# A change to a kernel

A Trainium2 kernel in Tile. Each change is traced through the code before it is run; then its result is given, and at the end why.

## The inputs

From the reference program:

~~~python
D_MODEL = 1024
BATCH = 1
SEQ = 256
DEPTH = 2
N_MIXERS = 2
N_EVEN = (DEPTH + 1) // 2
N_ODD = DEPTH // 2
MLA_HEADS = 16
QK_NOPE = 64
QK_ROPE = 32
V_DIM = 64
Q_LORA = 384
KV_LORA = 256
MLA_IN = Q_LORA + KV_LORA + QK_ROPE
ROPE_THETA = 10000.0
Q_BLOCK = 128
NEG_INF = -1e30
S5_GROUP = 16
S5_GROUPS = D_MODEL // S5_GROUP
S5_STATE = 64
DT_MIN = 0.001
DT_MAX = 0.1
D_FF = 2816
N_EXPERTS = 8
TOP_K = 2
D_FF_EXPERT = 3584
EPS = 1e-6
kernel_name = "hybrid_mla_s5_moe_trunk"
~~~

## The kernel

This version passes the check below. Parts that the changes do not touch are left out, as marked.

~~~python
import math
from contextlib import ExitStack, nullcontext
import numpy as np
import concourse.bass as bass
import concourse.tile as tile
from concourse import mybir
from concourse._compat import with_exitstack
F32 = mybir.dt.float32
F32R = mybir.dt.float32r
BF16 = mybir.dt.bfloat16
I32 = mybir.dt.int32
AF = mybir.ActivationFunctionType
ALU = mybir.AluOpType
AX = mybir.AxisListType
PSUM = bass.MemoryType.PSUM
P = 128
D = 1024
KB = D // P
TOK = 256
TB = TOK // P
EPS = 1e-6
HEADS = 16
NPAIR = HEADS // 2
QL, KVL, PE = 384, 256, 32
SCALE = 1.0 / math.sqrt(96.0)
DFF = 2816
NFB = DFF // P
CH = 8
NCK = TOK // CH
UNIT = 2048
PRI = 0
STEPS = 1
SIDE = 0
ORDER = "S0 X-1 Z1 T-2 A-1 G2 U-1 P0 Q0 H2"
MANP = ""
REACH = 3
STOP0 = "ffn"
STOP1 = "s5"
GATE = 0
NPRE = 1
# ... lines 41 to 44 left out
KEEP = ("M0", "M1", "M2", "M3", "E", "F")
PF = "S1:M0 S3:M1 S5:M2"
YB = 1
XM = 1
NL = 1
KP = 5
QP = 0
RG = 3
KE = 1
VK = 1
WT = 4
LG = 4
OQ = 0
SQ = 3
DE = 0
DT = 3
DB = 5
DG = 0
M0 = 7
KVT = 2
WOF = "000000420"
SG = 16
NQ = 3
XE = "vector"
HOLD = 1
PROL = "0:T0 1:T1 2:A0 2:X0"
AQ = "spspspsp"
KBUF = 3
MANUAL = 0
RING, RING2, LOOK = 4, 4, 2
LOOK2 = 3
NE = 8
FF = 3584
CHUNKS = [[256] + [512] * 6 + [256]] + [[512] * 7] * 7
NUNIT = FF * 3 // 256
MAGIC = 12582912.0
# ... lines 81 to 87 left out
SAFE_PI = 3.1415925
C_ID, C_TRI, C_IOTA, C_INVF, C_E8, C_SGN = 0, 128, 256, 384, 400, 408
C_N = 410
G_MIX0, G_FFN0, G_MIX1, G_FFN1, G_Q, G_KV, G_D = 0, 8, 16, 24, 32, 35, 37
G_N = 45
class Trunk:
    def __init__(self, ctx, tc, a, out):
        self.tc, self.nc, self.a, self.out = tc, tc.nc, a, out
        pool = lambda name, **k: ctx.enter_context(tc.tile_pool(name=name, **k))
        self.const = pool("const", bufs=1)
        self.small = pool("small", bufs=2)
        self.rings = [(pool("ring", bufs=RING), "w")] * RING
        self.nunit, self.lo_gate = 0, None
        self.plan()
        self.sps, self.nsp = [pool("sp", bufs=LOOK + 1)] * (LOOK + 1), 0
        self.look = LOOK
        self.act = pool("act", bufs=1)
        self.tmp = pool("tmp", bufs=2)
        self.ps = pool("ps", bufs=1, space=PSUM)
    def acc(self, name="acc"):
        return self.ps.tile([P, 512], F32, tag="acc", name=name, bufs=4)
    def gu(self, shape=(P, 512), name="gu"):
        return self.ps.tile(list(shape), F32, tag="gu", name=name, bufs=2)
    def tp(self, shape=(P, 512), name="tp"):
        return self.ps.tile(list(shape), F32, tag="tp", name=name, bufs=2)
    def plan(self):
        a = self.a
        P_ = self.parts = []
        self.marks = {}
        uid = 0
        def unit(src, *parts):
            nonlocal uid
            uid += 1
            return [(uid, src, c0, c1) for c0, c1 in parts]
# ... lines 122 to 163 left out
    def early(self, tag):
        u, src, _, _ = self.parts[self.marks["moe"] + 2 * self.nearly]
        self.nearly += 1
        t = self.keep.tile([P, UNIT], F32, tag=tag, name="w")
        self.nc.sync.dma_start(t, src)
        self.units[u] = t
    def fetch(self):
        while self.seen < min(self.cap, self.ahead + self.reach):
            u, src, c0, c1 = self.parts[self.seen]
            if u not in self.units:
                k = max(p[3] for p in self.parts[self.seen:self.seen + 8] if p[0] == u)
                q, tag = self.rings[self.nunit % len(self.rings)]
                t = q.tile([P, UNIT], F32, tag=tag, name="w")
                self.nunit += 1
                self.nc.sync.dma_start(t[:, :k], src)
                self.units[u] = t
            self.seen += 1
    def split(self):
        nc = self.nc
        while self.ahead < min(len(self.parts), self.stop) and self.ahead <= self.pos + self.look:
            self.fetch()
            u, src, c0, c1 = self.parts[self.ahead]
            w = self.units[u]
            sp = self.sps[self.nsp % len(self.sps)]
            self.nsp += 1
            hi = sp.tile([P, 1024], F32R, tag="whi", name="whi")
            lo = sp.tile([P, 1024], F32R, tag="wlo", name="wlo")
            k = c1 - c0
            nc.scalar.copy(hi[:, :k], w[:, c0:c1])
            with self.behind(self.lo_gate):
                self.lo_dve = nc.vector.tensor_sub(lo[:, :k], w[:, c0:c1], hi[:, :k].bitcast(F32))
            self.queue[self.ahead] = hi, lo
            self.ahead += 1
    def upto(self, key=None):
        self.stop = self.marks[key] + (NPRE2 if key == "s5" else 0) if key else len(self.parts)
        self.split()
    def part(self, n=1):
        self.split()
        self.pos += n
        got = [self.queue.pop(self.pos - n + i) for i in range(n)]
        return got if n > 1 else got[0]
    def mm3(self, out, lh, ll, rh, rl, first, last):
        mm = self.nc.tensor.matmul
        mm(out, lhsT=lh, rhs=rh, start=first, stop=False)
        mm(out, lhsT=lh, rhs=rl, start=False, stop=False)
        mm(out, lhsT=ll, rhs=rh, start=False, stop=last)
    def rsqrt(self, ss, name):
        v, n = self.nc.vector, ss.shape[1]
        t = lambda k: self.small.tile([P, n], F32, tag=f"rq{k}{n}", name=f"{name}{k}")
# ... lines 213 to 229 left out
    def behind(self, *ins):
        st = ExitStack()
        for i in ins:
            if i is not None:
                st.enter_context(self.tc.issue_after(getattr(i, "ins", i)))
        return st
# ... lines 236 to 253 left out
    def xT(self, name):
        hi = self.act.tile([P, KB, TOK], F32R, tag="xh", name=name + "h")
        lo = self.act.tile([P, KB, TOK], F32R, tag="xl", name=name + "l")
        return hi, lo
    def rms(self, h, name, late=None):
        nc, v = self.nc, self.nc.vector
        ss = self.small.tile([P, TB, 2], F32, tag="ssr", name=name + "ss")
        jk = self.tmp.tile([P, D], F32, tag="xn", name=name + "jk")
        for tb in range(TB):
            for i in range(2):
                s = slice(i * 512, (i + 1) * 512)
                src = h[tb] if isinstance(h, list) else h[:, tb, :]
                with self.behind(late if tb == TB - 1 and i else None):
                    nc.scalar.activation(jk[:, s], src[:, s], AF.Square, scale=1.0 / math.sqrt(D), accum_out=ss[:, tb, i:i + 1])
        return self.rsqrt(ss, name)
    def raw_T(self, h, g, name):
        src = h if isinstance(h, list) else [h[:, tb, :] for tb in range(TB)]
        hi, lo = self.xT(name)
        with self.tc.high_priority(offset=PRI):
            self.to_T([[src[tb][:, i * P:(i + 1) * P] for i in range(KB)] for tb in range(TB)], g, hi, lo)
        return hi, lo
    def norm(self, h, g, name):
        nc, v = self.nc, self.nc.vector
        x = [self.tmp.tile([P, D], F32, tag="xn", name=name + "xn") for _ in range(TB)]
        ss = self.small.tile([P, TB, 2], F32, tag="ssr", name=name + "ss")
# ... lines 279 to 289 left out
    def sincos(self, pool, ang, out_c, out_s, shape, tag):
        v = self.nc.vector
        for out, off, add in ((out_c, 0.25, math.pi / 2), (out_s, 0.0, 0.0)):
            k = pool.tile(shape, F32, tag=tag + "k", name=tag + "k")
            r = pool.tile(shape, F32, tag=tag + "r", name=tag + "r")
# ... lines 295 to 304 left out
    def exp(self, pool, out, x, shape, tag):
        v = self.nc.vector
        n = lambda i, dt=F32: pool.tile(shape, dt, tag=f"{tag}{i}", name=f"{tag}{i}")
# ... lines 308 to 321 left out
    def consts(self):
        nc, c, a = self.nc, self.const, self.a
        nc.sync.dma_start(self.cst[:, P:], a["cst"][:, P:])
        self.identb = c.tile([P, P], BF16, name="identb")
        nc.gpsimd.tensor_copy(self.identb, self.ident)
        self.maskb = c.tile([P, P], BF16, name="maskb")
        mask = self.tmp.tile([P, P], F32, tag="xn", name="mask")
        nc.sync.dma_start(mask, a["mask"])
        nc.gpsimd.tensor_copy(self.maskb, mask)
    def rope_tables(self):
        nc, c = self.nc, self.const
        pos = c.tile([P, TB], I32, name="pos")
        nc.sync.dma_start(pos, self.a["pos"])
        posf = c.tile([P, TB], F32, name="posf")
        nc.vector.tensor_copy(posf, pos)
        ang = c.tile([P, TB, 16], F32, name="ang")
        for tb in range(TB):
            nc.vector.tensor_scalar(ang[:, tb, :], self.cst[:, C_INVF:C_INVF + 16], posf[:, tb:tb + 1], None, op0=ALU.mult)
        self.cos = c.tile([P, TB, 16], F32, name="cos")
        self.sin = c.tile([P, TB, 16], F32, name="sin")
        self.sincos(self.small, ang, self.cos, self.sin, [P, TB, 16], "rp")
    def rope(self, m, src, nh, cos, sin, outs):
        nc = self.nc
        A = m.tile([P, nh, 2, 16], F32, tag=f"ra{nh}", name="ra")
        B = m.tile([P, nh, 2, 16], F32, tag=f"rb{nh}", name="rb")
        s3 = src.rearrange("p (n f) -> p n f", f=16)
        bc = lambda t: t[:, None, :].to_broadcast([P, 2 * nh, 16])
        nc.vector.tensor_tensor(A.rearrange("p n t f -> p (n t) f"), s3, bc(cos), op=ALU.mult)
        nc.vector.tensor_tensor(B.rearrange("p n t f -> p (n t) f"), s3, bc(sin), op=ALU.mult)
        for o in outs:
            e0, e1 = [nc.gpsimd if nh > 1 and RG >> i & 1 else nc.vector for i in range(2)]
            e0.tensor_tensor(o[:, :, 0, :], A[:, :, 0, :], B[:, :, 1, :], op=ALU.subtract)
            e1.tensor_tensor(o[:, :, 1, :], A[:, :, 1, :], B[:, :, 0, :], op=ALU.add)
    def mla(self):
        with self.tc.tile_pool(name="mla", bufs=1, reuse_waits="tile") as m:
            with self.tc.tile_pool(name="mlat", bufs=1, reuse_waits="tile") as t:
                st = self.mla_proj(m, t)
            with self.tc.tile_pool(name="mlap", bufs=1, reuse_waits="tile") as t:
                return self.mla_attend(m, t, *st)
    def mla_proj(self, m, t):
        nc, a = self.nc, self.a
        x1 = self.act.tile([P, TB, D], F32, tag="h1", name="x0")
        x = [x1[:, i, :] for i in range(TB)]
        self.cst = self.const.tile([P, C_N], F32, name="cst")
        self.prm = self.const.tile([P, G_N], F32, name="prm")
        nc.sync.dma_start(self.cst[:, 0:P], a["cst"][:, 0:P])
        for tb in range(TB):
# ... lines 369 to 371 left out
        self.ident = self.cst[:, C_ID:C_ID + P]
        self.fetch()
        self.consts()
        xh, xl = self.raw_T(x, G_MIX0, "n0")
# ... lines 376 to 381 left out
        for kb in range(KB):
# ... lines 383 to 388 left out
        knh = m.tile([P, NPAIR, 2, TOK], F32R, name="knh")
        knl = m.tile([P, NPAIR, 2, TOK], F32R, name="knl")
        kph = m.tile([P, 4, TOK], F32R, name="kph")
        kpl = m.tile([P, 4, TOK], F32R, name="kpl")
# ... lines 393 to 398 left out
        for tb in range(TB):
            q = t.tile([P, QL], F32, tag="cq", name="cq", bufs=2)
            k = t.tile([P, KVL + PE], F32, tag="ckv", name="ckv", bufs=2)
# ... lines 402 to 405 left out
        cqh = t.tile([P, 3, TOK], F32R, name="cqh")
        cql = t.tile([P, 3, TOK], F32R, name="cql")
        self.to_T(cq, G_Q, cqh, cql)
        ss = self.small.tile([P, 2 * TB], F32, tag="ss2", name="ss2")
        jk = t.tile([P, QL], F32, tag="jk", name="jk", bufs=1)
        gq = self.behind(self.t_act, self.t_dve) if M0 & 4 else ExitStack()
        for tb, (q, k) in enumerate(raw):
# ... lines 413 to 415 left out
        sq = m.tile([P, TB], F32, name="sq")
        nc.vector.tensor_scalar(sq, r[:, 0:TB], SCALE, None, op0=ALU.mult)
        ckv, kpe = [], []
        for tb, (q, k) in enumerate(raw):
            nc.vector.tensor_scalar(k[:, :KVL], k[:, :KVL], r[:, TB + tb:TB + tb + 1], None, op0=ALU.mult)
            ckv.append([k[:, i * P:(i + 1) * P] for i in range(2)])
            kp = t.tile([P, 4, 2, 16], F32, tag="kp", name="kp", bufs=2)
# ... lines 423 to 426 left out
        qnh = m.tile([P, NPAIR, TOK], F32R, name="qnh")
        qnl = m.tile([P, NPAIR, TOK], F32R, name="qnl")
        qph = m.tile([P, 4, TOK], F32R, name="qph")
        qpl = m.tile([P, 4, TOK], F32R, name="qpl")
        pn = [self.acc("pqn") for _ in range(4)]
        pq = [self.gu(name="pqp") for _ in range(TB)]
        for kb in range(3):
            if kb == KVT:
                kvh = t.tile([P, 2, TOK], F32R, name="kvh")
                kvl = t.tile([P, 2, TOK], F32R, name="kvl")
# ... lines 437 to 455 left out
        for tb in range(TB):
            o = t.tile([P, HEADS, 2, 16], F32, tag="qp", name="qp", bufs=2)
# ... lines 458 to 463 left out
        vh = m.tile([P, TB, NPAIR, 3, 64], F32R, name="vh")
        vl = m.tile([P, TB, NPAIR, 3, 64], F32R, name="vl")
# ... lines 466 to 489 left out
        for kb, i in order if VK else sorted(order, key=lambda o: o[1]):
# ... lines 491 to 501 left out
    def mla_attend(self, m, t, sq, qnh, qnl, qph, qpl, knh, knl, kph, kpl, vh, vl):
        nc, a = self.nc, self.a
        h1 = self.act.tile([P, TB, D], F32, tag="h1", name="h1")
        nc.sync.dma_start(h1, a["xp"])
        oh, ol = self.xT("oT")
        def scores(pr):
            pool = self.acc if pr % 2 else self.gu
            S = [pool(name="S") for _ in range(TB)]
# ... lines 510 to 517 left out
            nm = self.small.tile([P, TB, 2], F32, tag="nm", name="nm", bufs=3)
            rs = self.small.tile([P, 2, TB], F32, tag="rsum", name="rsum", bufs=3)
            p = t.tile([P, 2, 3 * P], F32, tag="p", name="p", bufs=2)
# ... lines 521 to 531 left out
            rr = self.small.tile([P, 2, TB], F32, tag="rr", name="rr", bufs=3)
# ... lines 533 to 537 left out
        def p_T(p):
            pt = self.tp(name="pT")
            for i in range(3):
                nc.tensor.transpose(pt[:, i * P:(i + 1) * P], p[:, i * P:(i + 1) * P], self.ident)
            th = t.tile([P, 3 * P], F32R, tag="pth", name="pth", bufs=4)
            tl = t.tile([P, 3 * P], F32R, tag="ptl", name="ptl", bufs=4)
            nc.scalar.copy(th, pt[:, :3 * P])
            nc.vector.tensor_sub(tl, pt[:, :3 * P], th.bitcast(F32))
            return th, tl
# ... lines 547 to 565 left out
        def wo_mm(n, pr, tb, w):
            ts, s = slice(tb * P, (tb + 1) * P), slice((pr % 2) * 512, (pr % 2 + 1) * 512)
            self.mm3(po[n][tb], oh[:, pr, ts], ol[:, pr, ts], w[0][:, s], w[1][:, s], pr == 0, pr == NPAIR - 1)
            if pr == NPAIR - 1:
                hs = h1[:, tb, n * 512:(n + 1) * 512]
                self.h_dve = nc.vector.tensor_tensor(hs, hs, po[n][tb], op=ALU.add)
        def wo_part(n, pr):
            if pr == 0:
                po[n] = [self.acc("po") for _ in range(TB)]
            if pr % 2 == 0:
                self.wo = self.part()
            for tb in range(TB):
                wo_mm(n, pr, tb, self.wo)
# ... lines 579 to 600 left out
    def ffn(self, h, f, side):
        nc, a = self.nc, self.a
        xh, xl = self.norm(h, G_FFN0, "n1")
# ... lines 604 to 611 left out
        def gate_up(fb):
# ... lines 613 to 620 left out
            sl = f.tile([P, TOK], F32, tag="sl", name="sl", bufs=2)
            nc.scalar.activation(sl, pg[:, 0, :], AF.Silu)
            nc.vector.tensor_mul(sl, sl, pg[:, 1, :])
            th = f.tile([P, TOK], F32R, tag="th", name="th", bufs=3)
            tl = f.tile([P, TOK], F32R, tag="tl", name="tl", bufs=3)
# ... lines 626 to 628 left out
        def down_part(fb):
            wh, wl = self.part()
            th, tl = hT.pop(fb)
            for tb in range(TB):
                ts = slice(tb * P, (tb + 1) * P)
                for n in range(2):
                    s = slice(n * 512, (n + 1) * 512)
                    self.mm3(po[tb][n], th[:, ts], tl[:, ts], wh[:, s], wl[:, s], fb == 0, fb == NFB - 1)
# ... lines 637 to 647 left out
        for tb in range(TB):
# ... lines 649 to 651 left out
    def cmul(self, pool, outs, x, y, shape, tag):
        v = self.nc.vector
        t = [pool.tile(shape, F32, tag=f"{tag}{i}", name=f"{tag}{i}") for i in range(2)]
        v.tensor_tensor(t[0], x[0], y[0], op=ALU.mult)
        v.tensor_tensor(t[1], x[1], y[1], op=ALU.mult)
        v.tensor_tensor(outs[0], t[0], t[1], op=ALU.subtract)
        t = [pool.tile(shape, F32, tag=f"{tag}{i}", name=f"{tag}{i}") for i in range(2)]
        v.tensor_tensor(t[0], x[0], y[1], op=ALU.mult)
        v.tensor_tensor(t[1], x[1], y[0], op=ALU.mult)
        v.tensor_tensor(outs[1], t[0], t[1], op=ALU.add)
    def s5_tables(self, m, t):
        nc, a, v = self.nc, self.a, self.nc.vector
        G = 64
        inp = (self.tmp.tile([P, 3, G], F32, tag="xn", name="s5p") if GATE else t.tile([P, 3, G], F32, name="s5p"))
        nc.sync.dma_start(inp, a["s5p"])
        sgn = self.cst[:, C_SGN + 1:C_SGN + 2]
        n = lambda nm: t.tile([P, G], F32, tag="z_" + nm, name="z_" + nm)
# ... lines 669 to 679 left out
        self.pr = m.tile([P, 9, G], F32, name="pr")
        self.pi = m.tile([P, 9, G], F32, name="pi")
        self.m8 = m.tile([P, G], F32, name="m8")
# ... lines 683 to 700 left out
        g = t.tile([P, 2, G], F32, name="gri")
# ... lines 702 to 716 left out
        H = (t.tile([P, 8, G], F32, name="Hr"), t.tile([P, 8, G], F32, name="Hi"))
        gb = [g[:, i:i + 1, :].to_broadcast([P, 8, G]) for i in range(2)]
        self.Bt = m.tile([P, 2, G], F32, name="Bt")
# ... lines 720 to 725 left out
        E = self.keep.tile([P, G, NCK], F32, tag="E", name="E")
        F = self.keep.tile([P, G, NCK], F32, tag="F", name="F")
# ... lines 728 to 731 left out
        for i in range(7):
            q = (t.tile([P, G], F32, tag="rc", name="rc", bufs=2), t.tile([P, G], F32, tag="rs", name="rs", bufs=2))
# ... lines 734 to 749 left out
        self.M = [self.keep.tile([P, 16, P], F32, tag=f"M{i}", name=f"M{i}") for i in range(4)]
        for b in range(8):
            gs = slice(b * 8, b * 8 + 8)
            B = t.tile([P, 2, 8, 16], F32, tag="Bb", name="Bb", bufs=2)
            nc.sync.dma_start(B, a["s5bc"][b][:, 2:4])
            mt = [t.tile([P, 8, 8, 16], F32, tag=f"mt{i}", name=f"mt{i}") for i in range(2)]
# ... lines 756 to 766 left out
    def s5(self, h, m, t):
        nc, a, v = self.nc, self.a, self.nc.vector
        mm = nc.tensor.matmul
        sgn = self.cst[:, C_SGN:C_SGN + 1]
        xh, xl = self.raw_T(h, G_MIX1, "n2")
        with self.behind((None, self.h_dve, self.t_dve)[H1 // 8 % 4]):
            self.upto("moe")
        r2 = self.rms(h, "n2", self.t_act if H1 & 32 else None)
        ones = t.tile([P, P], F32, tag="U", name="ones", bufs=2)
        nc.gpsimd.memset(ones, 1.0)
        dg = t.tile([P, TOK], F32, tag="z", name="dg", bufs=1)
        for tb in range(TB):
            v.tensor_scalar(dg[:, tb * P:(tb + 1) * P], self.ident, r2[:, tb:tb + 1], None, op0=ALU.mult)
        pR = self.tp((P, TOK), name="pR")
        mm(pR, lhsT=ones, rhs=dg, start=True, stop=True)
        R = t.tile([P, 1, TOK], F32, tag="yd", name="R", bufs=2)
        nc.scalar.copy(R[:, 0, :], pR)
        uT = t.tile([P, KB, TOK], F32, name="uT")
        gh, gl = self.xT("gT")
        CP, T, M8, BT, U, W, Y, XS = {}, {}, {}, {}, {}, {}, {}, {}
        flip = [0]
        def alt(shape, name):
            flip[0] ^= 1
            return (self.gu, self.tp)[flip[0]](shape, name)
        def tables(b):
            gs = slice(b * 8, b * 8 + 8)
            bc = t.tile([P, 4, 8, 16], F32, tag="bc", name="bc", bufs=2)
            nc.sync.dma_start(bc, a["s5bc"][b])
            cp = t.tile([P, 8, 9, 16], F32, tag="cp", name="cp", bufs=KBUF)
            ct = t.tile([P, 8, 9, 16], F32, tag="t16", name="ct", bufs=2)
            for i, (o, z) in enumerate(((cp, self.pr), (ct, self.pi))):
                v.tensor_tensor(o, bc[:, i, :, None, :].to_broadcast([P, 8, 9, 16]),
                                z[:, :, gs].rearrange("p j g -> p g j")[:, :, :, None].to_broadcast([P, 8, 9, 16]), op=ALU.mult)
            v.tensor_tensor(cp, cp, ct, op=ALU.add)
            bt = [t.tile([P, 8, 16], F32, tag=f"bt{i}", name=f"bt{i}") for i in range(2)]
            for i in range(2):
                v.tensor_tensor(bt[i], bc[:, 2 + i], self.Bt[:, i, gs, None].to_broadcast([P, 8, 16]), op=ALU.mult)
            v.tensor_tensor(bt[0], bt[0], bt[1], op=ALU.add)
            m8 = t.tile([P, 8, NCK], F32, tag="m8b", name="m8b", bufs=2)
            nc.gpsimd.tensor_copy(m8, self.m8[:, gs, None].to_broadcast([P, 8, NCK]))
            nc.gpsimd.memset(m8[:, :, 0:1], 0.0)
            CP[b], M8[b], BT[b] = cp, m8, bt[0]
        def local(b):
            cp, bt = CP[b], BT.pop(b)
            kk = t.tile([16, 8, P], F32, tag="t16", name="kk", bufs=2)
            tt = T[b] = t.tile([P, 8, P], F32, tag="tt", name="tt", bufs=KBUF)
            nc.gpsimd.memset(tt, 0.0)
            for q in range(2):
                pk = alt((16, 4, P), name="pkk")
                for i in range(4):
                    g = q * 4 + i
                    mm(pk[:, i, :], lhsT=bt[:, g, :], rhs=cp[:, g, 0:8, :].rearrange("p d h -> p (d h)"), start=True, stop=True)
                nc.scalar.copy(kk[:, q * 4:q * 4 + 4, :], pk)
            for jj in range(8):
                j = 7 - jj
                (nc.gpsimd if AQ[jj] == "p" else nc.scalar if AQ[jj] == "a" else nc.sync).dma_start(tt[16 * jj:16 * jj + 16, :, 16 * j:P], kk[:, :, 0:P - 16 * j])
        def rot(src, E, F, name):
            t1 = t.tile([P, 8 * NCK], F32, tag="t1", name=name + "1", bufs=2)
            t2 = t.tile([P, 8 * NCK], F32, tag="t2", name=name + "2", bufs=2)
            v.tensor_tensor(t1, src, E, op=ALU.mult)
            v.tensor_tensor(t2[0:64], src[64:P], F[64:P], op=ALU.mult)
            v.tensor_tensor(t2[64:P], src[0:64], F[0:64], op=ALU.mult)
            return t1, t2
        def chunks(b):
            X = self.tmp.tile([NCK, 8, 8, 16], F32, tag="xn", name="X")
            for q in range(2):
                px = alt((NCK, 4, P), name="px")
                for i in range(4):
                    j = 7 - (q * 4 + i)
                    nc.tensor.transpose(px[:, i, :], uT[:, b, j * NCK:(j + 1) * NCK], self.ident)
                nc.scalar.copy(X[:, :, q * 4:q * 4 + 4, :], px.rearrange("c j (g h) -> c g j h", g=8))
            XS[b] = X
        def chunkT(b):
            X = XS.pop(b)
            pu = alt((P, 8, NCK), name="pU")
            for g in range(8):
                nc.tensor.transpose(pu[:, g, :], X[:, g].rearrange("c j h -> c (j h)"), self.ident[0:NCK, 0:NCK])
            U[b] = t.tile([P, 8, NCK], F32, tag="U", name="U", bufs=2)
            nc.scalar.copy(U[b], pu)
        def states(b):
            gs = slice(b * 8, b * 8 + 8)
            u = U[b]
            S = alt((P, 8, NCK), name="pS")
            for g in range(8):
                mm(S[:, g, :], lhsT=self.M[b // 2][:, b % 2 * 8 + g, :], rhs=u[:, g, :], start=True, stop=True)
            fl = lambda z: z.rearrange("p g c -> p (g c)")
            E, F = fl(self.E[:, gs, :]), fl(self.F[:, gs, :])
            t1, t2 = rot(fl(S), E, F, "ri")
            v.tensor_tensor(t1, t1, t2, op=ALU.add)
            z = t.tile([P, 8 * NCK], F32, tag="z", name="z", bufs=1)
            v.tensor_tensor_scan(z, fl(M8.pop(b)), t1, 0.0, op0=ALU.mult, op1=ALU.add)
            t1, t2 = rot(z, E, F, "ro")
            w = t.tile([P, 8, NCK], F32, tag="W", name="W", bufs=2)
            nc.gpsimd.memset(w[:, :, 0:1], 0.0)
            sh = lambda z: z.rearrange("p (g c) -> p g c", g=8)[:, :, 0:NCK - 1]
            v.tensor_tensor(w[:, :, 1:NCK], sh(t1), sh(t2), op=ALU.subtract)
            W[b] = w
        def output(b, qs=(0, 1)):
            u, w, cp, tt = U[b], W[b], CP[b], T[b]
            if 0 in qs:
                Y[b] = self.tmp.tile([NCK, 8, 8, 16], F32, tag="xn", name="Y")
            y = Y[b]
            for q in qs:
                py = alt((NCK, 4, P), name="py")
                for i in range(4):
                    g = q * 4 + i
                    mm(py[:, i, :], lhsT=u[:, g, :], rhs=tt[:, g, :], start=True, stop=False)
                    mm(py[:, i, :], lhsT=w[:, g, :], rhs=cp[:, g, 1:9, :].rearrange("p d h -> p (d h)"), start=False, stop=True)
                nc.scalar.copy(y[:, :, q * 4:q * 4 + 4, :], py.rearrange("c g (j h) -> c j g h", j=8))
        def gelu(b):
            y = Y.pop(b)
            yt = alt((P, 8, NCK), name="yT")
            for j in range(8):
                nc.tensor.transpose(yt[:, j, :], y[:, j].rearrange("c g h -> c (g h)"), self.ident[0:NCK, 0:NCK])
            yd = t.tile([P, TOK], F32, tag="yd", name="yd", bufs=2)
            v.scalar_tensor_tensor(yd, uT[:, b, :], self.prm[:, G_D + b:G_D + b + 1], yt.rearrange("p j c -> p (j c)"),
                                   op0=ALU.mult, op1=ALU.add)
            nc.scalar.activation(yd, yd, AF.Gelu_apprx_tanh)
            nc.scalar.copy(gh[:, b, :], yd)
            v.tensor_sub(gl[:, b, :], yd, gh[:, b, :].bitcast(F32))
        pz = {}
        def glu(nh, b, tbs=(0, 1)):
            if b == 0 and 0 in tbs:
                pz[nh] = [[self.acc("pz") for _ in range(2)] for _ in range(TB)]
            if 0 in tbs:
                self.wg = self.part()
            wh, wl = self.wg
            for tb in tbs:
                ts = slice(tb * P, (tb + 1) * P)
                for i in range(2):
                    s = slice(i * 512, (i + 1) * 512)
                    self.mm3(pz[nh][tb][i], gh[:, b, ts], gl[:, b, ts], wh[:, s], wl[:, s], b == 0, b == KB - 1)
        def glu_out(nh):
            for tb in range(TB):
                sg = self.tmp.tile([P, 512], F32, tag="xn", name="sg")
                nc.scalar.activation(sg, pz[nh][tb][1], AF.Sigmoid)
                v.tensor_mul(sg, sg, pz[nh][tb][0])
                hs = h[:, tb, nh * 512:(nh + 1) * 512]
                v.tensor_add(hs, hs, sg)
        steps = dict(T=tables, A=local, X=chunks, U=chunkT, S=states, P=lambda b: output(b, (0,)), Q=lambda b: output(b, (1,)),
                     Z=gelu, G=lambda b: glu(0, b, (0,)), H=lambda b: glu(0, b, (1,)))
        pq = {}
        def quarter(q, us, pools=None):
            if 0 in us:
                pq[q] = [p(name="pq") for p in pools] if pools else [self.acc("pq") for _ in range(TB)]
            for u in us:
                wh, wl = self.part()
                for tb in range(TB):
                    ts = slice(tb * P, (tb + 1) * P)
                    for i in range(2):
                        b = 2 * u + i
                        s = slice(i * 512, (i + 1) * 512)
                        self.mm3(pq[q][tb], gh[:, b, ts], gl[:, b, ts], wh[:, s], wl[:, s], b == 0, b == KB - 1)
        def quarter_out(q):
            for tb in range(TB):
                sg = self.tmp.tile([P, 256], F32, tag="xn", name="sg")
                nc.scalar.activation(sg, pq[q][tb][:, 256:512], AF.Sigmoid)
                v.tensor_mul(sg, sg, pq[q][tb][:, 0:256])
                hs = h[:, tb, 512 + q * 256:768 + q * 256]
                v.tensor_add(hs, hs, sg)
# ... lines 927 to 929 left out
        pf = [z.split(":") for z in PF.split()]
        def run(w, k):
            if 0 <= k < 8 and (w, k) not in done:
                done.add((w, k))
                steps[w](k)
                for e, tag in pf:
                    if e == f"{w}{k}":
                        self.early(tag)
        for u in range(4):
            pu = self.gu((P, 2, TOK), name="pu")
            for i in range(2):
                wh, wl = self.part()
                for kb in range(KB):
                    s = slice(kb * P, (kb + 1) * P)
                    self.mm3(pu[:, i, :], wh[:, s], wl[:, s], xh[:, kb, :], xl[:, kb, :], kb == 0, kb == KB - 1)
            v.tensor_tensor(uT[:, 2 * u:2 * u + 2, :], pu, R.to_broadcast([P, 2, TOK]), op=ALU.mult)
            for w in PROL.split():
                if int(w[0]) == u:
                    run(w[2], int(w[3:]))
        for i in range(-4, 16):
            for w in ORDER.split():
                if NQ and (w[0], i - int(w[1:])) == ("G", 7):
                    quarter(0, range(NQ), (self.gu, self.tp))
                run(w[0], i - int(w[1:]))
        glu_out(0)
        def rest(piece):
            quarter(0, range(NQ, 4))
            quarter_out(0)
            quarter(1, range(RB0))
            piece(0)
            quarter(1, range(RB0, RB1))
            piece(1)
            quarter(1, range(RB1, 4))
            quarter_out(1)
            piece(2)
        return rest
    def route(self, h, m, rest):
        nc, a, v = self.nc, self.a, self.nc.vector
        mm = nc.tensor.matmul
        one = lambda shape, nm, dt=F32: m.tile(shape, dt, name=nm)
# ... lines 970 to 975 left out
        ones = self.identb
# ... lines 977 to 981 left out
        self.gbuf = [m.tile([P, KB, 2, P], F32R, name=n) for n in ("gh", "gl")]
        xh, xl = self.x3 = [z.rearrange("p k a t -> p k (a t)") for z in self.gbuf]
# ... lines 984 to 1001 left out
        lo16 = self.tmp.tile([2 * NE, TOK], F32, tag="xn", name="lo16")
        last["c"] = v.tensor_copy(lo16, plg)
        lg = self.gu((P, TB, NE), name="lg")
        for tb in range(TB):
            mm(lg[:, tb, :], lhsT=lo16[:, tb * P:(tb + 1) * P], rhs=fold, start=tb == 0, stop=tb == TB - 1)
        self.xnh = self.act.tile([P, TB, D], F32R, tag="xh", name="xnh")
        self.xnl = self.act.tile([P, TB, D], F32R, tag="xl", name="xnl")
# ... lines 1009 to 1023 left out
        for tb in range(TB):
            v.max(out=mx[:, tb, :], in_=lgs[:, tb, :])
        for tb in range(TB):
# ... lines 1027 to 1046 left out
    def gates(self, m):
# ... lines 1048 to 1050 left out
        d = m.tile([P, 4, TB], F32, name="gt")
# ... lines 1052 to 1057 left out
        for tb in range(TB):
            v.tensor_scalar(oh[:, tb, 0, :], oh[:, tb, 0, :], d[:, 2, tb:tb + 1], None, op0=ALU.mult)
            v.scalar_tensor_tensor(self.comb[:, tb, :], oh[:, tb, 1, :], d[:, 3, tb:tb + 1], oh[:, tb, 0, :], op0=ALU.mult, op1=ALU.add)
    def experts(self, h, m, half):
        nc, a, v = self.nc, self.a, self.nc.vector
        mm = nc.tensor.matmul
        gath, hT, y = {}, {}, {}
        sel, rsl = {}, {}
        def choose(e):
            S = sel[e] = m.tile([P, TB, 2, P], F32R, tag="S", name="S")
            for tb in range(TB):
                self.s_dve = v.tensor_tensor(S[:, tb], self.cst[:, None, C_IOTA:C_IOTA + P].to_broadcast([P, 2, P]),
                                             self.slot[:, half, tb, e:e + 2, None].to_broadcast([P, 2, P]), op=ALU.is_equal)
        def gather(e, q):
            S = sel[e].rearrange("p t a b -> p t (a b)")
# ... lines 1073 to 1086 left out
        def back(e):
            S = sel[e]
# ... lines 1089 to 1092 left out
            ST = m.tile([P, 2, TOK], F32R, tag="ST", name="ST", bufs=2)
# ... lines 1094 to 1098 left out
            rs = m.tile([P, 2], F32, tag="rs", name="rs", bufs=2)
# ... lines 1100 to 1103 left out
        def up(e, c, prev):
# ... lines 1105 to 1132 left out
            sl = self.tmp.tile([P, w], F32, tag="xn", name="sl")
# ... lines 1134 to 1138 left out
        def squares(h):
            jk = self.tmp.tile([P, D], F32, tag="xn", name="n3jk")
            st = self.small.tile([P, TB], F32, tag="sst", name="n3st")
            for tb in range(TB):
                nc.scalar.activation(jk, h[:, tb, :], AF.Square, scale=1.0 / math.sqrt(D), accum_out=st[:, tb:tb + 1])
            self.r3 = m.tile([P, TB], F32, name="r3")
            v.tensor_copy(self.r3, self.rsqrt(st[:, :, None], "n3"))
# ... lines 1146 to 1160 left out
        def dense_out():
            pa = self.pa
            z = self.dn = self.tmp.tile([P, TB, 2, 256], F32R, tag="xn", name="z")
            sg = self.tmp.tile([P, TB, 256], F32, tag="xn", name="dsl")
            for tb in range(TB):
                sl, rt = sg[:, tb], self.r3[:, tb:tb + 1]
                nc.scalar.activation(sl, pa[tb][:, 0:256], AF.Silu, scale=rt)
                v.scalar_tensor_tensor(sl, pa[tb][:, 256:512], rt, sl, op0=ALU.mult, op1=ALU.mult)
                nc.scalar.copy(z[:, tb, 0], sl)
                v.tensor_sub(z[:, tb, 1], sl, z[:, tb, 0].bitcast(F32))
        def dense_turn():
            S = sel[0].rearrange("p t a b -> p t (a b)")
            th = m.tile([P, 2, P], F32R, tag="th", name="th")
            tl = m.tile([P, 2, P], F32R, tag="tl", name="tl")
# ... lines 1175 to 1184 left out
        def turn(e, c):
# ... lines 1186 to 1192 left out
            th = m.tile([P, n, P], F32R, tag="th", name="th")
            tl = m.tile([P, n, P], F32R, tag="tl", name="tl")
# ... lines 1195 to 1197 left out
        def down(e, c, after=None):
# ... lines 1199 to 1219 left out
        def copy_y(e, n):
            yy = self.tmp.tile([P, 2, 512], F32R, tag="xn", name="yy")
            nc.scalar.copy(yy[:, 0], y[e][n])
            self.y_dve = v.tensor_sub(yy[:, 1], y[e][n], yy[:, 0].bitcast(F32))
            return yy
        def add(e, n, yy, tb):
            ps = self.tp(name="psc")
            for z in range(2):
                mm(ps, lhsT=gath[e][:, tb * P:(tb + 1) * P], rhs=yy[:, z], start=z == 0, stop=z == 1)
            s = slice(n * 512, (n + 1) * 512)
            v.scalar_tensor_tensor(h[:, tb, s], ps, self.comb[:, tb, e:e + 1], h[:, tb, s], op0=ALU.mult, op1=ALU.add)
        def scatter(e):
            for n in range(2):
                yy = copy_y(e, n)
                for tb in range(TB):
                    add(e, n, yy, tb)
        halves = []
        def spare(name):
            q, tag = self.rings[self.nunit % len(self.rings)]
            self.nunit += 1
            return q.tile([P, UNIT], F32, tag=tag, name=name)
        def final_start():
            gF = spare("gF")[:, 0:D]
            nc.sync.dma_start(gF, a["gF"].to_broadcast([P, D]))
            x = spare("fx").rearrange("p (t d) -> p t d", t=TB)
            jk = spare("fjk").rearrange("p (t d) -> p t d", t=TB)
            return gF, x, jk
        def final(fs):
            gF, x, jk = fs
            ss = self.small.tile([P, TB, 2], F32, tag="ssr", name="fss")
# ... lines 1250 to 1279 left out
    def moe(self, h, m, rest):
        self.route(h, m, rest)
        self.experts(h, m, 0)
        n = self.nc.values_load(self.cnt[0:1, 0:1], min_val=0, max_val=TOK)
        with self.tc.If(n > P):
            self.plan_moe()
            self.cap = len(self.parts)
            self.experts(h, m, 1)
@with_exitstack
def trunk_kernel(ctx: ExitStack, tc: tile.TileContext, a, out, stage=9):
# ... lines 1290 to 1297 left out
    t.keep = ctx.enter_context(tc.tile_pool(name="keep", bufs=1, reuse_waits="tile"))
    with tc.tile_pool(name="s5m", bufs=1, reuse_waits="tile") as sm:
        with tc.tile_pool(name="ffn", bufs=1, reuse_waits="tile") as f:
# ... lines 1301 to 1307 left out
        with tc.tile_pool(name="s5t", bufs=1, reuse_waits="tile") as f:
            rest = t.s5(h, sm, f)
    with tc.tile_pool(name="moe", bufs=1, reuse_waits="tile") as m, \
            tc.tile_pool(name="sp2", bufs=max(1, LOOK2 - LOOK), reuse_waits="tile") as s2, \
            tc.tile_pool(name="ring2", bufs=RING2, reuse_waits="tile") as r2:
# ... lines 1313 to 1323 left out
def pack(inputs):
# ... lines 1325 to 1338 left out
    cst[:, C_INVF:C_INVF + 16] = (np.float32(10000.0) ** (-np.arange(0, 32, 2, dtype=np.float32) / np.float32(32))).astype(np.float32)
    cst[:, C_E8:C_E8 + 8] = np.arange(8)
    cst[:, C_SGN] = np.where(i < 64, 1.0, -1.0)
    cst[:, C_SGN + 1] = np.where(i < 64, -1.0, 1.0)
    o["cst"] = cst
    col = lambda v: v.reshape(-1, P).T
    o["prm"] = c(np.concatenate([col(f("mix_norm")[0]), col(f("ffn_norm")[0]), col(f("mix_norm")[1]), col(f("ffn_norm")[1]),
                                 col(f("mla_q_norm")[0]), col(f("mla_kv_norm")[0]), col(f("s5_d")[0])], axis=1))
    o["mla_in"] = c(f("mla_w_in")[0].reshape(4, 2, P, 672).transpose(0, 2, 1, 3).reshape(4, P, 2 * 672))
    uq = f("mla_w_uq")[0].reshape(3, P, HEADS, 96)
    o["mla_uq"] = c(np.concatenate([uq[..., :64].reshape(3, P, 1024), uq[..., 64:].reshape(3, P, 512)], axis=2))
    kv = f("mla_w_ukv")[0].reshape(2, P, HEADS, 2, 64)
    o["mla_ukv"] = c(kv.transpose(3, 1, 0, 2, 4).reshape(2, P, 2048))
    o["mla_o"] = c(f("mla_w_o")[0].reshape(2, 4, P, 2, 512).transpose(3, 0, 2, 1, 4).reshape(4, P, UNIT))
    gu = np.stack([f("ffn_w_gate")[0], f("ffn_w_up")[0]], axis=1).reshape(KB, P, 2, NFB, P)
    o["ffn_gu"] = c(gu.transpose(3, 1, 0, 2, 4).reshape(NFB, P, UNIT))
    o["ffn_dn"] = c(f("ffn_w_down")[0].reshape(NFB // 2, 2, P, D).transpose(0, 2, 1, 3).reshape(NFB // 2, P, UNIT))
    lre, lim, ldt = f("s5_lambda_re")[0], f("s5_lambda_im")[0], f("s5_log_dt")[0]
    two = lambda u, v: np.concatenate([u, v], axis=0)
    o["s5p"] = c(np.stack([two(lre.T, lre.T), two(lim.T, lim.T), np.broadcast_to(ldt[None, :], (P, 64))], axis=1))
    blk = lambda u, v: c(np.stack([two(u, v), two(v, u)], axis=1).reshape(P, 2, 8, 8, 16).transpose(2, 0, 1, 3, 4))
    sb = blk(f("s5_b_re")[0].transpose(1, 0, 2), f("s5_b_im")[0].transpose(1, 0, 2))
    sc = blk(f("s5_c_re")[0].transpose(2, 0, 1), f("s5_c_im")[0].transpose(2, 0, 1))
    o["s5bc"] = c(np.concatenate([sc, sb], axis=2))
    o["s5_in"] = c(f("s5_w_in")[0].reshape(KB, P, 4, 2, P).transpose(2, 1, 3, 0, 4).reshape(4, P, UNIT))
    glu = f("s5_w_glu")[0].reshape(4, 2, P, 2, 2, 512)
    glu = glu.transpose(4, 0, 2, 1, 3, 5)
    fine = glu[1].reshape(2, 2, P, 2, 2, 2, 256).transpose(5, 0, 2, 1, 3, 4, 6)
    o["s5_glu"] = c(np.concatenate([glu[0].reshape(4, P, UNIT), fine.reshape(4, P, UNIT)]))
    o["wr"] = c(f("moe_w_router")[0].reshape(KB, P, NE).transpose(1, 0, 2).reshape(P, KB * NE))
    o["gF"] = c(f("final_norm").reshape(1, D))
    w = np.empty((NE, NUNIT, P, UNIT), np.float32)
    wg, wu, wd = [f(k)[0] for k in ("moe_w_gate", "moe_w_up", "moe_w_down")]
# ... lines 1372 to 1386 left out
def kernel(**inputs):
# ... lines 1388 to 1392 left out
    for name, v in pack(inputs).items():
        arrays[f"in_{name}"] = v
        args[name] = nc.dram_tensor(f"in_{name}", v.shape, mybir.dt.from_np(v.dtype), kind="ExternalInput").ap()
    out = nc.dram_tensor("out_0", (TOK, D), F32, kind="ExternalOutput").ap()
# ... lines 1397 to 1401 left out
~~~

## The check

Each version is built for the chip and then run in the instruction-level simulator with its race detector on. The run must end, and the outputs must be finite and agree with the reference within bounds. A version can fail by a data race, a semaphore race, a deadlock, NaN or inf, wrong values, a read of memory that it has not written, or a refusal by the build. The simulator fills memory that was never written with NaN and refuses most reads of bytes that still belong to an earlier tile. Tile gives a tile its slot at its first write; tiles of one tag take their slots in the order in which the code first writes them, while other ready work may be reordered; a deadlock over slots is found when the kernel is built. The race detector takes semaphore waits and drains, with what follows from them, as order. Queue order serves between TensorE's matmuls and transposes, except in the row-tile case below; on another engine it does not order a compute instruction's write after an earlier compute instruction's read, whatever the distance. It also counts as data races, when nothing orders them, two engines on one PSUM bank and 32-partition quadrant, reads included; two matmuls from different row tiles of one tiling mode into one bank and quadrant; and two Pool instructions in which different Q7 cores both read or both write the same 16 partitions, the cores being counted from each operand's start partition. A wait on an engine's compute instruction covers its earlier compute instructions. Most reads of SBUF or PSUM bytes last written under another tensor's name are refused, padding included.

## Change 1, to the kernel above

~~~diff
--- before.py
+++ after.py
@@ -31,7 +31,7 @@
 PRI = 0
 STEPS = 1
 SIDE = 0
-ORDER = "S0 X-1 Z1 T-2 A-1 G2 U-1 P0 Q0 H2"
+ORDER = "S0 Z1 T-2 A-1 G2 U-1 P0 H2"
 MANP = ""
 REACH = 3
 STOP0 = "ffn"
@@ -67,7 +67,7 @@
 NQ = 3
 XE = "vector"
 HOLD = 1
-PROL = "0:T0 1:T1 2:A0 2:X0"
+PROL = "0:T0 1:T1 2:A0"
 AQ = "spspspsp"
 KBUF = 3
 MANUAL = 0
@@ -88,8 +88,8 @@
 SAFE_PI = 3.1415925
 C_ID, C_TRI, C_IOTA, C_INVF, C_E8, C_SGN = 0, 128, 256, 384, 400, 408
 C_N = 410
-G_MIX0, G_FFN0, G_MIX1, G_FFN1, G_Q, G_KV, G_D = 0, 8, 16, 24, 32, 35, 37
-G_N = 45
+G_MIX0, G_FFN0, G_MIX1, G_FFN1, G_Q, G_KV = 0, 8, 16, 24, 32, 35
+G_N = 37
 class Trunk:
     def __init__(self, ctx, tc, a, out):
         self.tc, self.nc, self.a, self.out = tc, tc.nc, a, out
@@ -772,16 +772,8 @@
         with self.behind((None, self.h_dve, self.t_dve)[H1 // 8 % 4]):
             self.upto("moe")
         r2 = self.rms(h, "n2", self.t_act if H1 & 32 else None)
-        ones = t.tile([P, P], F32, tag="U", name="ones", bufs=2)
-        nc.gpsimd.memset(ones, 1.0)
-        dg = t.tile([P, TOK], F32, tag="z", name="dg", bufs=1)
-        for tb in range(TB):
-            v.tensor_scalar(dg[:, tb * P:(tb + 1) * P], self.ident, r2[:, tb:tb + 1], None, op0=ALU.mult)
-        pR = self.tp((P, TOK), name="pR")
-        mm(pR, lhsT=ones, rhs=dg, start=True, stop=True)
-        R = t.tile([P, 1, TOK], F32, tag="yd", name="R", bufs=2)
-        nc.scalar.copy(R[:, 0, :], pR)
-        uT = t.tile([P, KB, TOK], F32, name="uT")
+        dd = t.tile([16, 64, 16], F32, name="dd")
+        nc.sync.dma_start(dd, a["s5_dd"])
         gh, gl = self.xT("gT")
         CP, T, M8, BT, U, W, Y, XS = {}, {}, {}, {}, {}, {}, {}, {}
         flip = [0]
@@ -811,12 +803,15 @@
             kk = t.tile([16, 8, P], F32, tag="t16", name="kk", bufs=2)
             tt = T[b] = t.tile([P, 8, P], F32, tag="tt", name="tt", bufs=KBUF)
             nc.gpsimd.memset(tt, 0.0)
+            pk = alt((P, 2, P), name="pkk")
             for q in range(2):
-                pk = alt((16, 4, P), name="pkk")
                 for i in range(4):
-                    g = q * 4 + i
-                    mm(pk[:, i, :], lhsT=bt[:, g, :], rhs=cp[:, g, 0:8, :].rearrange("p d h -> p (d h)"), start=True, stop=True)
-                nc.scalar.copy(kk[:, q * 4:q * 4 + 4, :], pk)
+                    g = 2 * i + q
+                    mm(pk[32 * i:32 * i + 16, q, :], lhsT=bt[:, g, :], rhs=cp[:, g, 0:8, :].rearrange("p d h -> p (d h)"),
+                       start=True, stop=True)
+            for i in range(4):
+                nc.scalar.copy(kk[:, 2 * i:2 * i + 2, :], pk[32 * i:32 * i + 16])
+            v.tensor_tensor(kk[:, :, 0:16], kk[:, :, 0:16], dd[:, b * 8:b * 8 + 8, :], op=ALU.add)
             for jj in range(8):
                 j = 7 - jj
                 (nc.gpsimd if AQ[jj] == "p" else nc.scalar if AQ[jj] == "a" else nc.sync).dma_start(tt[16 * jj:16 * jj + 16, :, 16 * j:P], kk[:, :, 0:P - 16 * j])
@@ -827,20 +822,11 @@
             v.tensor_tensor(t2[0:64], src[64:P], F[64:P], op=ALU.mult)
             v.tensor_tensor(t2[64:P], src[0:64], F[0:64], op=ALU.mult)
             return t1, t2
-        def chunks(b):
-            X = self.tmp.tile([NCK, 8, 8, 16], F32, tag="xn", name="X")
-            for q in range(2):
-                px = alt((NCK, 4, P), name="px")
-                for i in range(4):
-                    j = 7 - (q * 4 + i)
-                    nc.tensor.transpose(px[:, i, :], uT[:, b, j * NCK:(j + 1) * NCK], self.ident)
-                nc.scalar.copy(X[:, :, q * 4:q * 4 + 4, :], px.rearrange("c j (g h) -> c g j h", g=8))
-            XS[b] = X
         def chunkT(b):
-            X = XS.pop(b)
             pu = alt((P, 8, NCK), name="pU")
             for g in range(8):
-                nc.tensor.transpose(pu[:, g, :], X[:, g].rearrange("c j h -> c (j h)"), self.ident[0:NCK, 0:NCK])
+                o = b % 2 * P + g * 16
+                nc.tensor.transpose(pu[:, g, :], XS[b // 2][:, :, o:o + 16], self.ident[0:NCK, 0:NCK])
             U[b] = t.tile([P, 8, NCK], F32, tag="U", name="U", bufs=2)
             nc.scalar.copy(U[b], pu)
         def states(b):
@@ -861,26 +847,22 @@
             sh = lambda z: z.rearrange("p (g c) -> p g c", g=8)[:, :, 0:NCK - 1]
             v.tensor_tensor(w[:, :, 1:NCK], sh(t1), sh(t2), op=ALU.subtract)
             W[b] = w
-        def output(b, qs=(0, 1)):
+        def output(b):
             u, w, cp, tt = U[b], W[b], CP[b], T[b]
-            if 0 in qs:
-                Y[b] = self.tmp.tile([NCK, 8, 8, 16], F32, tag="xn", name="Y")
-            y = Y[b]
-            for q in qs:
-                py = alt((NCK, 4, P), name="py")
+            py = Y[b] = alt((P, 2, P), name="py")
+            for q in range(2):
                 for i in range(4):
-                    g = q * 4 + i
-                    mm(py[:, i, :], lhsT=u[:, g, :], rhs=tt[:, g, :], start=True, stop=False)
-                    mm(py[:, i, :], lhsT=w[:, g, :], rhs=cp[:, g, 1:9, :].rearrange("p d h -> p (d h)"), start=False, stop=True)
-                nc.scalar.copy(y[:, :, q * 4:q * 4 + 4, :], py.rearrange("c g (j h) -> c j g h", j=8))
+                    g = 2 * i + q
+                    mm(py[32 * i:32 * i + 32, q, :], lhsT=u[:, g, :], rhs=tt[:, g, :], start=True, stop=False)
+                for i in range(4):
+                    g = 2 * i + q
+                    mm(py[32 * i:32 * i + 32, q, :], lhsT=w[:, g, :], rhs=cp[:, g, 1:9, :].rearrange("p d h -> p (d h)"),
+                       start=False, stop=True)
         def gelu(b):
-            y = Y.pop(b)
-            yt = alt((P, 8, NCK), name="yT")
-            for j in range(8):
-                nc.tensor.transpose(yt[:, j, :], y[:, j].rearrange("c g h -> c (g h)"), self.ident[0:NCK, 0:NCK])
-            yd = t.tile([P, TOK], F32, tag="yd", name="yd", bufs=2)
-            v.scalar_tensor_tensor(yd, uT[:, b, :], self.prm[:, G_D + b:G_D + b + 1], yt.rearrange("p j c -> p (j c)"),
-                                   op0=ALU.mult, op1=ALU.add)
+            py = Y.pop(b)
+            yd = t.tile([P, CH, NCK], F32, tag="yd", name="yd", bufs=2)
+            v.transpose(yd, py.rearrange("p q (j h) -> p j q h", j=CH))
+            yd = yd.rearrange("p j c -> p (j c)")
             nc.scalar.activation(yd, yd, AF.Gelu_apprx_tanh)
             nc.scalar.copy(gh[:, b, :], yd)
             v.tensor_sub(gl[:, b, :], yd, gh[:, b, :].bitcast(F32))
@@ -903,8 +885,7 @@
                 v.tensor_mul(sg, sg, pz[nh][tb][0])
                 hs = h[:, tb, nh * 512:(nh + 1) * 512]
                 v.tensor_add(hs, hs, sg)
-        steps = dict(T=tables, A=local, X=chunks, U=chunkT, S=states, P=lambda b: output(b, (0,)), Q=lambda b: output(b, (1,)),
-                     Z=gelu, G=lambda b: glu(0, b, (0,)), H=lambda b: glu(0, b, (1,)))
+        steps = dict(T=tables, A=local, U=chunkT, S=states, P=output, Z=gelu, G=lambda b: glu(0, b, (0,)), H=lambda b: glu(0, b, (1,)))
         pq = {}
         def quarter(q, us, pools=None):
             if 0 in us:
@@ -935,17 +916,28 @@
                 for e, tag in pf:
                     if e == f"{w}{k}":
                         self.early(tag)
-        for u in range(4):
-            pu = self.gu((P, 2, TOK), name="pu")
+        for n in range(2):
+            pu = [self.acc("pu") for _ in range(TB)]
+            for u in range(2):
+                for hf in range(2):
+                    wh, wl = self.part()
+                    for k in range(2):
+                        kb = 4 * u + 2 * hf + k
+                        s = slice(k * 512, (k + 1) * 512)
+                        for tb in range(TB):
+                            ts = slice(tb * P, (tb + 1) * P)
+                            self.mm3(pu[tb], xh[:, kb, ts], xl[:, kb, ts], wh[:, s], wl[:, s], kb == 0, kb == KB - 1)
+                for w in PROL.split():
+                    if int(w[0]) == 2 * n + u:
+                        run(w[2], int(w[3:]))
+            ut = self.tmp.tile([P, TB, 512], F32, tag="xn", name="ut")
+            for tb in range(TB):
+                nc.scalar.activation(ut[:, tb, :], pu[tb], AF.Copy, scale=r2[:, tb:tb + 1])
             for i in range(2):
-                wh, wl = self.part()
-                for kb in range(KB):
-                    s = slice(kb * P, (kb + 1) * P)
-                    self.mm3(pu[:, i, :], wh[:, s], wl[:, s], xh[:, kb, :], xl[:, kb, :], kb == 0, kb == KB - 1)
-            v.tensor_tensor(uT[:, 2 * u:2 * u + 2, :], pu, R.to_broadcast([P, 2, TOK]), op=ALU.mult)
-            for w in PROL.split():
-                if int(w[0]) == u:
-                    run(w[2], int(w[3:]))
+                X = XS[2 * n + i] = t.tile([NCK, CH, 2 * P], F32, tag="X", name="X", bufs=2)
+                for j in range(CH):
+                    tb, jj = divmod(j, CH // TB)
+                    nc.scalar.dma_start(X[:, j, :], ut[jj * NCK:(jj + 1) * NCK, tb, i * 2 * P:(i + 1) * 2 * P])
         for i in range(-4, 16):
             for w in ORDER.split():
                 if NQ and (w[0], i - int(w[1:])) == ("G", 7):
@@ -1343,7 +1335,7 @@
     o["cst"] = cst
     col = lambda v: v.reshape(-1, P).T
     o["prm"] = c(np.concatenate([col(f("mix_norm")[0]), col(f("ffn_norm")[0]), col(f("mix_norm")[1]), col(f("ffn_norm")[1]),
-                                 col(f("mla_q_norm")[0]), col(f("mla_kv_norm")[0]), col(f("s5_d")[0])], axis=1))
+                                 col(f("mla_q_norm")[0]), col(f("mla_kv_norm")[0])], axis=1))
     o["mla_in"] = c(f("mla_w_in")[0].reshape(4, 2, P, 672).transpose(0, 2, 1, 3).reshape(4, P, 2 * 672))
     uq = f("mla_w_uq")[0].reshape(3, P, HEADS, 96)
     o["mla_uq"] = c(np.concatenate([uq[..., :64].reshape(3, P, 1024), uq[..., 64:].reshape(3, P, 512)], axis=2))
@@ -1360,7 +1352,10 @@
     sb = blk(f("s5_b_re")[0].transpose(1, 0, 2), f("s5_b_im")[0].transpose(1, 0, 2))
     sc = blk(f("s5_c_re")[0].transpose(2, 0, 1), f("s5_c_im")[0].transpose(2, 0, 1))
     o["s5bc"] = c(np.concatenate([sc, sb], axis=2))
-    o["s5_in"] = c(f("s5_w_in")[0].reshape(KB, P, 4, 2, P).transpose(2, 1, 3, 0, 4).reshape(4, P, UNIT))
+    o["s5_in"] = c(f("s5_w_in")[0].reshape(2, 4, P, 2, 512).transpose(3, 0, 2, 1, 4).reshape(4, P, UNIT))
+    dd = np.zeros((16, 64, 16), np.float32)
+    dd[np.arange(16), :, np.arange(16)] = f("s5_d")[0].T
+    o["s5_dd"] = dd
     glu = f("s5_w_glu")[0].reshape(4, 2, P, 2, 2, 512)
     glu = glu.transpose(4, 0, 2, 1, 3, 5)
     fine = glu[1].reshape(2, 2, P, 2, 2, 2, 256).transpose(5, 0, 2, 1, 3, 4, 6)
~~~

### Trace

1. Inventory, in diff order.
 - ORDER and PROL lose the X and Q steps. G_D goes and G_N becomes 37.
 - `ones`, `dg`, `pR`, `R` and `uT` go; `dd` [16,64,16] comes, loaded from `a["s5_dd"]`.
 - `local`: one PSUM tile `pk` (P,2,P), outputs at partitions 32i, four copies to `kk`, and an add of `dd`.
 - `chunks` goes; `chunkT` transposes a strided slice of `XS[b // 2]`.
 - `output` and `gelu`: `py` stays in PSUM with groups at partitions 32i, then a DVE transpose.
 - `steps` is shortened.
 - The input projection is token-major: `pu` in tag acc, `ut` in tag xn, `X` in tag "X" (bufs=2), filled by DMA from the scalar queue.
 - `pack`: `prm` without `s5_d`, a new `s5_in` layout, and `s5_dd`.

2. Constants. `prm` now has 8·4 + 3 + 2 = 37 columns, equal to G_N. The only printed use of G_D, in `gelu`, is removed.

3. `s5_dd`. The target `dd[np.arange(16), :, np.arange(16)]` has shape (16,64), so `f("s5_d")[0].T` must be (16,64). That holds for a (64,16) parameter, which S5_GROUPS and S5_GROUP suggest; its declaration is not printed. The key reaches the device through the loop in `kernel` over `pack(inputs).items()`. The DMA writes all of `dd` before the add reads it.

4. `local`: do the partition offsets hold? `bt[:, g, :]` is [128,16], so M=16 and K=128, with output starts 0, 32, 64 and 96. All are legal column tiles, and there is one row tile. For i=0, q=0 gives g=0 and q=1 gives g=1; for i=3 they give g=6 and 7. `kk[:, 2 * i:2 * i + 2, :]` takes `pk[32i:32i+16]`, [16,2,128], which matches g=2i+q. The second `start=True` on a quadrant clears bits only, as the Trainium skill states under "PSUM — Partial Sum Buffer", and nothing accumulates there, so q=0 data stays. The copies read only the 16 written partitions. Closed.

5. The D term. `kk[h_in, g, d*16+h_out]` at d=0 gains D on the diagonal. This replaces the old `uT * prm` term and also needs u and the tables to agree on time order, which step 9 takes up.

6. `output` accumulation. For q=0, four starts in four quadrants come before their four stops. The q=1 starts come after every q=0 stop, so a cleared bit harms no open group. In the two matmuls of a pair M=32 and K=128. Closed.

7. `gelu`. The input block at partition group i and time j has rows c and 32 columns (q,h). A 32×32 block transpose puts column 16q+h on partition 32i+16q+h = 16(2i+q)+h = 16g+h. Column j·32+c is the old order of `yd`. The source is PSUM fp32, which VectorE may read; the Trainium skill gives DVE transpose as 32×32 blocks, which is what is needed. Whether the builder takes a [P,8,2,16] source for a [P,8,32] output is not shown.

8. Projection and weights. `s5_in` transposed (3,0,2,1,4) gives unit 2n+u, row p, then four kb of 512 columns. A 1024-wide part holds kb = 4u+2hf+k: first trip 0, last trip 4+2+1 = 7. Channels n·512+i·256+o suit `XS[2n+i]`, with o = b%2·128+16g. For b=5: XS[2], n=1, i=0, o=128+16g, channel 640+16g = 5·128+16g. Correct. `r2` scales per token, and tokens now lie on partitions. Correct.

9. Does the time order of X match the tables? The old `chunks` used `j = 7 - (q * 4 + i)`, so slot 0 of X held time block 7 and slot 7 held block 0. The tables keep that reversal: `j = 7 - jj` and `tt[16 * jj:16 * jj + 16, :, 16 * j:P]` with `kk[:, :, 0:P - 16 * j]`. At jj=0, j=7: rows 0–15 reach only columns 112–127, output time 7. At jj=7, j=0: rows 112–127 reach all columns. So rows 16jj of U must hold time 7−jj.
 The new code writes `X[:, j, :]` from `ut[jj * NCK:(jj + 1) * NCK, tb, ...]` with `divmod(j, 4)`. For j=0: tb=0, rows 0–31, time 0. For j=3: rows 96–127 of tb 0, time 3. For j=7: tb=1, rows 96–127, time 7. `ut` itself is unreversed, from `xh[:, kb, ts]`. `chunkT` transposes `XS[b // 2][:, :, o:o + 16]` in ascending slot order, so U rows 0–15 hold time 0, not 7.

10. Could something else undo this? The output side keeps ascending j: `gelu` makes column j·32+c as before. The `tt` loop is unchanged context, and the diff does not touch the code that fills `self.M` (partly left out). Thus `py` at time 7 gets D and lag 0 applied to u at time 0, while u at time 7 reaches every output time. The scan is mixed in the same way with M unchanged. Every chunk of S5 output is time-reversed in its input: finite and grossly wrong, feeding `gh`, the GLU and the residual `h`.

11. Does a deadlock over slots come first? X has two slots and four tiles, and XS[2] is written in code before `chunkT(0)` reads XS[0]. XS[2] waits for U0 and U1; before U1 come S0, T2 and A1, which need gu/tp slots, U[0], tables and slots of other tags. XS[3] waits for U2 and U3, hence for P0, S0, S1 and P1, which release U. None of these needs XS[2], XS[3] or a further xn tile, since Y no longer uses xn. The acc tag holds 2+2 `pu` tiles, freed by the `ut` copies, before `pz`. Ready work may be reordered, so no cycle is visible.

12. Other refusals. Space: `uT` releases 8 KiB, X takes 16 and `dd` 4; the total cannot be formed. A three-dimensional `in_` for the transpose and an `AF.Copy` with a pointer scale are unproven on the printed lines, though ACTIVATE takes a per-partition scale. Tile orders the in-place `kk` add before the DMAs that read `kk`.

13. Weighing. The certain fault is the lost reversal in `X[:, j, :]` against `j = 7 - jj` in `tt`, on every schedule. Build refusals remain only possible. The forecast is a run that ends with finite outputs that disagree with the reference.

Verdict before the run: it gives wrong values (chance of passing: 4 in 100).

### Result

The version was refused by the build.

~~~text
AssertionError: matmul: the stationary operand (lhsT) lowers to [[2048, 32], [256, 8], [1, 16]], which must be a [K, M] pattern with exactly one free dimension (got 3 dims including the partition dim); slice or rearrange lhsT so its free dims merge (the compiler back end: "RHS AP can only have one free dimension")
  line 1301, in trunk_kernel: rest = t.s5(h, sm, f)
  line 945, in s5: run(w[0], i - int(w[1:]))
  line 915, in run: steps[w](k)
  line 829, in chunkT: nc.tensor.transpose(pu[:, g, :], XS[b // 2][:, :, o:o + 16], self.ident[0:NCK, 0:NCK])
~~~

## Trying a fix

Step 12 left this operand unproven; the build settles it. `X` is `[NCK, CH, 2 * P]`, so `XS[b // 2][:, :, o:o + 16]` steps 2048 per partition over 32 chunks, 256 over 8 slots and 1 over 16 channels. Since 256 is not 16, the two free dims cannot merge, and the transpose passes this slice as lhsT. The removed `chunks` stored c, g, j, h, so `X[:, g]` merged. A repair needs (j, h) to merge into one free dim per group; the DMAs that fill `X` can place it so without another copy. The other printed stationary operands have one free dim. The same DMA line carries step 9's fault: slot j must hold time 7 - j for the unchanged `tt`, so its slot index is mended too.

~~~diff
--- before.py
+++ after.py
@@ -826,6 +826,6 @@
             pu = alt((P, 8, NCK), name="pU")
             for g in range(8):
-                o = b % 2 * P + g * 16
-                nc.tensor.transpose(pu[:, g, :], XS[b // 2][:, :, o:o + 16], self.ident[0:NCK, 0:NCK])
+                x = XS[b // 2][:, b % 2 * 8 + g].rearrange("c j h -> c (j h)")
+                nc.tensor.transpose(pu[:, g, :], x, self.ident[0:NCK, 0:NCK])
             U[b] = t.tile([P, 8, NCK], F32, tag="U", name="U", bufs=2)
             nc.scalar.copy(U[b], pu)
@@ -935,8 +935,9 @@
                 nc.scalar.activation(ut[:, tb, :], pu[tb], AF.Copy, scale=r2[:, tb:tb + 1])
             for i in range(2):
-                X = XS[2 * n + i] = t.tile([NCK, CH, 2 * P], F32, tag="X", name="X", bufs=2)
+                X = XS[2 * n + i] = t.tile([NCK, 16, CH, 16], F32, tag="X", name="X", bufs=2)
                 for j in range(CH):
                     tb, jj = divmod(j, CH // TB)
-                    nc.scalar.dma_start(X[:, j, :], ut[jj * NCK:(jj + 1) * NCK, tb, i * 2 * P:(i + 1) * 2 * P])
+                    src = ut[jj * NCK:(jj + 1) * NCK, tb, i * 2 * P:(i + 1) * 2 * P]
+                    nc.scalar.dma_start(X[:, :, CH - 1 - j, :], src.rearrange("c (g h) -> c g h", h=16))
         for i in range(-4, 16):
             for w in ORDER.split():
~~~

Each group's 8 slots of 16 channels are now 128 consecutive elements, so lhsT has one free dim, and rows 16jj of U hold time 7 - jj as `tt` expects. `X` keeps 2048 elements per partition, so space does not change; each DMA moves 16 runs of 64 bytes per partition. The build stopped before `output` and `gelu`, so the `v.transpose` of a [P,8,2,16] view into [P,8,32] may still be refused, as may the slots or the space total. A pass is somewhat likelier than not. Chance of passing: 57 in 100.

The patched version was refused by the build.

~~~text
ValueError: Not enough space for pool "s5t" with 72.5 kb per partition, max_allocated=0 in MemoryType.SB. There was 62.40625 kb per partition left
  Pool allocated at kernel.py:1301
  line 1394, in kernel: trunk_kernel(tc, args, out)
~~~

### A second try, on top of the first

The transpose is no longer refused; a space fault that it hid now shows. "s5t" asks for 72.5 KiB against 62.40625. The printed tiles, in KiB: `X` 16, `cp` 13.5, `tt` 12, `t16` 9, `dd` 4, `bc` 4, seven tags of two 1-KiB slots or 1 KiB in all (`m8b`, `t1`, `t2`, `U`, `W`, `yd`, `bt`) 13, `z` 1; sum 72.5. The change dropped `uT` (8) but added `X` and `dd` (20). At least 10.09375 must go. One slot for `X` saves 8; `dd` fetched per block in two 0.5-KiB slots saves 3. `X` is then loaded where `chunkT` first needs it, so that each load follows, in code, the transposes that free its slot; both `ut` tiles stay in tag xn, unused by the main loop otherwise.

~~~diff
--- before.py
+++ after.py
@@ -773,6 +773,5 @@
             self.upto("moe")
         r2 = self.rms(h, "n2", self.t_act if H1 & 32 else None)
-        dd = t.tile([16, 64, 16], F32, name="dd")
-        nc.sync.dma_start(dd, a["s5_dd"])
+        UT = {}
         gh, gl = self.xT("gT")
         CP, T, M8, BT, U, W, Y, XS = {}, {}, {}, {}, {}, {}, {}, {}
@@ -812,5 +811,7 @@
             for i in range(4):
                 nc.scalar.copy(kk[:, 2 * i:2 * i + 2, :], pk[32 * i:32 * i + 16])
-            v.tensor_tensor(kk[:, :, 0:16], kk[:, :, 0:16], dd[:, b * 8:b * 8 + 8, :], op=ALU.add)
+            dd = t.tile([16, 8, 16], F32, tag="dd", name="dd", bufs=2)
+            nc.sync.dma_start(dd, a["s5_dd"][:, b * 8:b * 8 + 8, :])
+            v.tensor_tensor(kk[:, :, 0:16], kk[:, :, 0:16], dd, op=ALU.add)
             for jj in range(8):
                 j = 7 - jj
@@ -824,4 +825,11 @@
             return t1, t2
         def chunkT(b):
+            if b % 2 == 0:
+                n, i = divmod(b // 2, 2)
+                X = XS[b // 2] = t.tile([NCK, 16, CH, 16], F32, tag="X", name="X", bufs=1)
+                for j in range(CH):
+                    tb, jj = divmod(j, CH // TB)
+                    src = UT[n][jj * NCK:(jj + 1) * NCK, tb, i * 2 * P:(i + 1) * 2 * P]
+                    nc.scalar.dma_start(X[:, :, CH - 1 - j, :], src.rearrange("c (g h) -> c g h", h=16))
             pu = alt((P, 8, NCK), name="pU")
             for g in range(8):
@@ -934,10 +942,5 @@
             for tb in range(TB):
                 nc.scalar.activation(ut[:, tb, :], pu[tb], AF.Copy, scale=r2[:, tb:tb + 1])
-            for i in range(2):
-                X = XS[2 * n + i] = t.tile([NCK, 16, CH, 16], F32, tag="X", name="X", bufs=2)
-                for j in range(CH):
-                    tb, jj = divmod(j, CH // TB)
-                    src = ut[jj * NCK:(jj + 1) * NCK, tb, i * 2 * P:(i + 1) * 2 * P]
-                    nc.scalar.dma_start(X[:, :, CH - 1 - j, :], src.rearrange("c (g h) -> c g h", h=16))
+            UT[n] = ut
         for i in range(-4, 16):
             for w in ORDER.split():
~~~

The pool falls to 72.5 - 8 - 3 = 61.5 KiB, under 62.40625. XS[1] waits only for U0 and U1, which precede its load in code, so the single slot closes no cycle; the two `ut` tiles are released after the last load, before `glu_out` needs xn. The time reversal is kept. What remains is what no run has yet reached: slots elsewhere, races around `py`, and the order of elements in `v.transpose`. A pass is likelier than not. Chance of passing: 66 in 100.

The patched version passed the check.

The run confirms a build without refusal and a run without races and within bounds, though not on a chip. The patch cures both refusals. It gives up loading `X` ahead of the main loop, its second slot and the single `dd` load.

The second try's "seven tags" are eight: six have two 1-KiB slots, and `bt0` and `bt1` take 0.5 each; 13 stands.

## Why change 1 failed

The rule, which the first message states, is that a stationary operand has one free dim; two merge only where the outer step equals the inner step times the inner count. Before the change, `chunks` wrote each group's (j, h) as one run of 128, so the flattened `X[:, g]` met it.

The second rule is that a pool takes, summed over its tags, slots times the largest tile, and must fit what is left. The same sum without `X` and `dd` but with `uT` is 60.5 KiB, so the first kernel stayed below the limit in the second message.

On a chip. The build refuses this version, so no program exists and nothing reaches a chip.

The trace in hindsight. Step 12 came nearest to the refusal, with "A three-dimensional `in_` for the transpose", but left it as unproven, and step 13 kept refusals "only possible". No step worked out the strides, though the printed shape gives them. The removed `X[:, g].rearrange("c j h -> c (j h)")` showed a flattened operand, and the new line dropped the flattening. The Trainium skill's TensorE page says that a transpose is a matmul with the data as one operand, so operand rules for matmul were due.

Step 12 also had the growth of 12 KiB and stopped at "the total cannot be formed". The pool's own total can be formed from the printed tiles; only the space left for it could not.

The lost time reversal of steps 9 and 10 is supported by the printed lines: `j = 7 - jj` stayed while `X[:, j, :]` ascended. The build stopped first, so its wrong values were never run. The patched version restores the order with `X[:, :, CH - 1 - j, :]`. Step 13's forecast of a run that ends was false: the build refusal came before any value.

To carry over. When a change replaces the tile behind a TensorE transpose or `lhsT`, write out the step and count of every free dim and check that each outer step equals the inner step times the inner count. Add up the pool that the new tiles join. Settle such build rules before ranking wrong values.
